# A change to a kernel

A Trainium2 kernel in raw Bass. Each change is traced through the code before it is run; then its result is given, and at the end why.

## The inputs

From the reference program:

~~~python
D_MODEL = 1024
BATCH = 1
SEQ = 256
DEPTH = 2
CHUNK = 64
GDN_HEADS = 8
GDN_DK = 128
GDN_DV = 128
GDN_CONV = 4
GDN_QK = GDN_HEADS * GDN_DK
GDN_V = GDN_HEADS * GDN_DV
GDN_IN = 2 * GDN_QK + 2 * GDN_V + 2 * GDN_HEADS
GDN_DT_MIN = 1e-3
GDN_DT_MAX = 1e-1
S5_GROUP = 16
S5_GROUPS = D_MODEL // S5_GROUP
S5_STATE = 64
S5_DT_MIN = 1e-3
S5_DT_MAX = 1e-1
D_FF = 11 * D_MODEL // 4
N_EXPERTS = 8
TOP_K = 2
D_FF_EXPERT = D_FF // 2
N_EVEN = (DEPTH + 1) // 2
N_ODD = DEPTH // 2
ALPHA = (2 * DEPTH) ** 0.25
BETA_INIT = (8 * DEPTH) ** -0.25
LN_EPS = 1e-5
NORM_EPS = 1e-6
DEPTH_2 = 1
PLE_DIM = 256
CONV_WIDTH = D_MODEL // 2
CONV_HEADS = 8
CONV_K = 3
SGU_WIDTH = D_MODEL // 2
SGU_HEADS = 8
SGU_HEAD_DIM = SGU_WIDTH // SGU_HEADS
CHUNK_2 = 128
MIX_WIDTH = CONV_WIDTH + SGU_WIDTH
IN_PROJ_WIDTH = 3 * CONV_WIDTH + 2 * SGU_WIDTH
N_GROUPS = 4
EXPERTS_PER_GROUP = 8
TOP_K_INNER = 2
D_EXPERT = D_MODEL // 2
EPS = 1e-6
_drawn_inputs = setup_inputs
def setup_inputs(seed=0):
    out = dict(first_inputs(seed))
    for name, value in second_inputs(seed + 1).items():
        if name != "x":
            out[name + "_2"] = value
    return out
def setup_inputs(seed=0):
    import zlib
    import numpy as np
    out = dict(_drawn_inputs(seed))
    spreads = {}
    factors = {'gdn_norm_g': 2.873,
     's5_lam_re': 8.0,
     's5_b_re': 3.083,
     's5_c_re': 3.142,
     'moe_b_router': 8.0,
     'g_sgu_2': 3.185,
     'b_group_2': 6.615,
     'b_router_2': 3.582,
     'g_ple_2': 7.891}
    for name, (base, spread) in spreads.items():
        noise = np.random.default_rng([zlib.crc32(name.encode()), seed]).standard_normal(out[name].shape)
        drawn = base * np.exp(spread * noise) if base else spread * noise
        out[name] = jnp.asarray(drawn.astype(out[name].dtype))
    for name, factor in factors.items():
        out[name] = (out[name] * factor).astype(out[name].dtype)
    return out
~~~

## The kernel

This version passes the check below. Parts that the changes do not touch are left out, as marked.

~~~python
from contextlib import ExitStack
from typing import NamedTuple
import numpy as np
import concourse.bass as bass
from concourse import mybir
F32 = mybir.dt.float32
F32R = mybir.dt.float32r
I32 = mybir.dt.int32
U32 = mybir.dt.uint32
ALU = mybir.AluOpType
ACT = mybir.ActivationFunctionType
AX = mybir.AxisListType
P = 128
SEQ, D = 256, 1024
HALVES, DC = SEQ // P, D // P
# ... lines 16 to 22 stand in the diff
STEP = 2
NSTEP = SEQ // STEP
FF_E = 1408
FF_BLOCKS = (4, 4, 3)
EXPERTS, SLOTS1 = 8, 128
GROUPS2, PER_GROUP = 4, 8
EXPERTS2 = GROUPS2 * PER_GROUP
PACK, SLOTS2, FF2 = 2, 64, 512
PACKS = EXPERTS2 // PACK
CONV2_TAPS, CW, SGU_HEADS = 3, 512, 8
ALPHA = 4.0 ** 0.25
LN_EPS, NORM_EPS = 1e-5, 1e-6
UNIT = 4096
RING = 3
# ... lines 37 to 45 left out
        self.sem, self.n = sem, 0
# ... lines 47 to 50 left out
def program(nc, I, out, upto="all"):
    ctx = ExitStack()
    with ctx:
# ... lines 54 to 56 left out
        def sem(name):
            if name not in sems:
                sems[name] = ctx.enter_context(nc.semaphore(name))
            return sems[name]
        xres = sb("xres", [P, HALVES, D])
        consts = sb("consts", [P, 18, P])
# ... lines 63 to 69 left out
        bank = [psum[:, i, :] for i in range(8)]
# ... lines 71 to 86 left out
        stats = cs(HALVES, 2, 6)
        mv = cs(HALVES, 2)
        rstd = cs(HALVES, 1)
# ... lines 90 to 100 left out
        g_cols = cs(3, DC)
# ... lines 102 to 107 left out
        w_r2, b_r2 = cr(DC, GROUPS2 + EXPERTS2), cr(GROUPS2 + EXPERTS2)
# ... lines 109 to 111 left out
        with nc.sbuf_tensor("sb_ring", [P, RING, UNIT], F32) as ring, \
                nc.sbuf_tensor("sb_xT", [P, DC, SEQ], F32) as xT, \
                nc.sbuf_tensor("sb_lnp", [P, 2, D], F32) as lnp, \
                nc.sbuf_tensor("sb_work", [P, WORK], F32) as work:
            pass
        ring_r = sb("ring_r", [P, RING, UNIT], F32R)
        xT_r = sb("xT_r", [P, DC, SEQ], F32R)
        lnp_r = sb("lnp_r", [P, 2, D], F32R)
        with nc.sbuf_tensor("sb_below_k0", [P, K0_AT], F32), \
                nc.sbuf_tensor("sb_k0_r", [P, D], F32R) as k0_r, \
                nc.sbuf_tensor("sb_below_ffn", [P, FFN_R_AT - K0_AT - D], F32), \
                nc.sbuf_tensor("sb_ffn_r", [P, 3 * D + 2 * SEQ], F32R) as ffn_r:
            pass
        with nc.sbuf_tensor("sb_below_gx", [P, GX_AT], F32), \
                nc.sbuf_tensor("sb_gx_r", [P, 4 * D], F32R) as gx_r, \
                nc.sbuf_tensor("sb_below_gw", [P, GW_AT - GX_AT - 4 * D], F32), \
                nc.sbuf_tensor("sb_gw_r", [P, 3, D], F32R) as gw_r:
# ... lines 129 to 134 left out
        S5_TMP, X2_AT, EXTRA_AT = 21664, 3 * D, 17920
# ... lines 136 to 139 left out
        x2_low = rounded("x2_low", X2_AT, DC, SEQ)
        y2_low = rounded("y2_low", X2_AT + DC * SEQ, DC, SEQ)
        ple_high = rounded("ple_high", EXTRA_AT, 3, D)
        ple_low = rounded("ple_low", 0, DC, SEQ)
        y2_high = rounded("y2_high", X2_AT + 2 * DC * SEQ, DC, SEQ)
# ... lines 145 to 151 stand in the diff
        out_even = rounded("out_even", XN_AT, 2, D)
        selT_packs = rounded("selT_packs", SEL_AT + 2 * HALVES * P + SEQ + 512, 2, SEQ)
# ... lines 154 to 156 left out
        with nc.sbuf_tensor("sb_spare", [P, UNIT], F32) as spare:
            pass
        s5_in_high = sb("s5_in_high", [P, 4, D], F32R)
        def bc(ap, axis, n):
            a = ap.unsqueeze(axis)
            shape = list(a.shape)
            shape[axis] = n
            return a.to_broadcast(shape)
# ... lines 165 to 170 left out
        x6_high, x6_low = x1_high, lnp_r
# ... lines 172 to 174 left out
        dve_link = Chain(sem("dve_link"))
        NLOADS = 10
        def phase(n):
            return 4 * (1 + BARRIERS.index(n))
        def phase_end(eng, n):
            eng.drain().then_inc(sem("phase_done"), 1)
            eng.wait_ge(sem("phase_done"), phase(n))
        def mm(o, lhsT, rhs, start=True, stop=True, **kw):
            return nc.tensor.matmul(o, lhsT, rhs, start=start, stop=stop, **kw)
        TSTAGE = {0: 0, 1: 1, 2: 2, 4: 3, 5: 4, 6: 5}
        D_S5IN, D_GLU, D_WIN2, D_WOUT2, D_PLE, D_END = 0, 8, 24, 44, 52, 60
        WOUT2_ORDER = ((0, 0), (0, 1), (1, 0), (1, 1), (0, 2), (0, 3), (1, 2), (1, 3))
# ... lines 187 to 199 left out
        def dn_piece(tile, p):
            u, i = dn_place(p)
            w = tile[:, u % RING, :].rearrange("p (k n) -> p k n", k=DC)
            return w[:, :, i * P:(i + 1) * P] if dn_columns(p) else w[:, 2 * i:2 * i + 2, :]
        def dn_buffer(p):
            t = s5_in_high if p < D_GLU else glu_high if p < D_WIN2 else mix_high if p < D_PLE else ple_high
            return t[:, p % 3, :].rearrange("p (k n) -> p k n", k=DC if dn_columns(p) else 2)
# ... lines 207 to 209 left out
                act.wait_ge(sem("dense_used"), p - 2)
# ... lines 211 to 214 left out
             .then_inc(sem("dense_low"), 1)
        def dn_columns_tensor(pe, p, o, xh, xlo):
            pe.wait_ge(sem("dense_low"), p + 1)
            wh_, wl_ = dn_buffer(p), dn_piece(ring_r, p)
# ... lines 219 to 222 left out
            ins.then_inc(sem("dense_used"), 1)
        def dn_rows_tensor(pe, p, o, xh, xlo):
            pe.wait_ge(sem("dense_low"), p + 1)
            i = dn_place(p)[1]
            wh_, wl_ = dn_buffer(p), dn_piece(ring_r, p)
            for h in range(HALVES):
                t = slice(h * P, (h + 1) * P)
                for k in range(2):
                    kk = 2 * i + k
                    mm(o[h], xh[:, kk, t], wh_[:, k, :], kk == 0, False)
                    mm(o[h], xlo[:, kk, t], wh_[:, k, :], False, False)
                    ins = mm(o[h], xh[:, kk, t], wl_[:, k, :], False, kk == DC - 1)
            ins.then_inc(sem("dense_used"), 1)
        def norm_stats(v, n, y, h, j, ins):
            dve_link(v, ins)
            ins = v.bn_stats(stats[:, h, j, :], y[:, h, 512 * j:512 * j + 512])
            if j == 1:
                row_moments(v, n, h, ins)
# ... lines 241 to 244 left out
        def row_moments(v, n, h, ins):
            dve_link(v, ins)
            dve_link(v, v.bn_aggr(mv[:, h, :], stats[:, h, :, :].rearrange("p a b -> p (a b)")))
            if n >= 4:
                dve_link(v, v.scalar_tensor_tensor(mv[:, h, 1:2], mv[:, h, 0:1], mv[:, h, 0:1], mv[:, h, 1:2], ALU.mult, ALU.add))
            dve_link(v, v.tensor_scalar(rtmp[:, h, :], mv[:, h, 1:2], LN_EPS if n < 4 else NORM_EPS, None, ALU.add))
            v.reciprocal(rtmp[:, h, :], rtmp[:, h, :]).then_inc(sem("var_inv"), 1)
        def rows_at(n):
            return 4 * ROWS_WRITTEN.index(n)
# ... lines 254 to 261 left out
                v.wait_ge(sem("rstd_ready"), 2 * n + h + 1)
                for f in quarters:
                    v.scalar_tensor_tensor(xn[:, h, f], xn[:, h, f], rstd[:, h, :], lnp[:, 1, f], ALU.mult, ALU.add)\
                     .then_inc(sem("rows_normed"), 1)
                return
            v.wait_ge(sem("rstd_ready"), 2 * n + h + 1)
            if n < 7:
                v.tensor_scalar(xn[:, h, :], y[:, h, :], rstd[:, h, :], None, ALU.mult).then_inc(sem("rows_normed"), 2)
            else:
                v.scalar_tensor_tensor(xn[:, h, :], y[:, h, :], rstd[:, h, :], lnp[:, 0, :], ALU.mult, ALU.mult)\
                 .then_inc(sem("rows_normed"), 2)
        def norm_vector(v, n, y, xn):
            for h in range(HALVES):
                norm_half(v, n, y, xn, h)
            v.wait_ge(sem("rows_normed"), rows_at(n) + 4)
        def norm_scalar(act, n):
            for h in range(HALVES):
                norm_root(act, n, h)
        def norm_root(act, n, h):
            act.wait_ge(sem("var_inv"), 2 * n + h + 1)
            act.activation(rstd[:, h, :], rtmp[:, h, :], ACT.Sqrt).then_inc(sem("rstd_ready"), 1)
        def turn_bank(n, h, q):
            return bank[2 * h + q if n == 0 else 4 + 2 * h + q]
        def turn_half(pe, n, xn, h):
            for q in range(2):
                rows = max(m for m in ROWS_WRITTEN if m <= n)
                pe.wait_ge(sem("rows_normed"), rows_at(rows) + 2 * h + (q + 1 if rows < 4 else 2))
                for c in range(4):
                    ins = pe.transpose(turn_bank(n, h, q)[:, c * P:(c + 1) * P],
                                       xn[:, h, (4 * q + c) * P:(4 * q + c + 1) * P], ident)
                ins.then_inc(sem("turned"), 1)
# ... lines 293 to 297 left out
            pe.wait_ge(sem("xT_ready"), 4 * (t + 1))
            if n in (0, 1):
                pe.wait_ge(sem("xl_ready"), 4 * (n + 1))
        def turn_evacuate(eng, n, gain, dst=None):
            for h in range(HALVES):
                turn_half_evacuate(eng, n, gain, dst, h)
# ... lines 304 to 306 left out
                eng.wait_ge(sem("turned"), 4 * t + 2 * h + q + 1)
# ... lines 308 to 313 left out
                ins.then_inc(sem("xT_ready"), 1)
# ... lines 315 to 325 left out
        S = cw(HEADS, P)
# ... lines 327 to 337 left out
        def bank3(b):
            return bank[b][:, :].rearrange("p (i c) -> p i c", i=HD)
# ... lines 340 to 394 left out
        def gdn_tensor(pe):
            for c in range(QKV):
# ... lines 397 to 399 left out
                wh_, wl_, o = gd_buffer(c), gd_piece(ring_r, c), bank[c % 4][:, 0:SEQ]
# ... lines 401 to 409 left out
            for j in range(2):
                if j == 1:
                    pe.wait_ge(sem("gates_vector"), 2)
                for i in range(4):
                    s = QKV + 4 * j + i
                    gd_split(pe, s)
                    wh_, wl_ = gd_buffer(s), gd_piece(ring_r, s)
                    for h in range(HALVES):
                        o, t = bank[4 + 2 * j + h][:, :], slice(h * P, (h + 1) * P)
                        for k in range(2):
                            kk = 2 * i + k
# ... lines 421 to 450 left out
            for G in range(NGRP):
# ... lines 452 to 468 left out
                for i in range(HD):
                    for c, r in enumerate(CH):
                        kk = kT[:, h0 + i, h * P + CHUNK * c:h * P + CHUNK * (c + 1)]
# ... lines 472 to 834 left out
                    v.wait_ge(sem("xT_ready"), 2 * h + q + 1)
# ... lines 836 to 913 left out
        def ffn_tensor(pe):
# ... lines 915 to 938 left out
            for h in range(HALVES):
                t = slice(h * P, (h + 1) * P)
                for s in range(FF_LAST, FF_PIECES):
# ... lines 942 to 945 left out
                    wh_, wl_, hh, hl = ff_buffer(s), ff_piece(ring_r, s), ff_hh[:, f % 3, :], ff_hl[:, f % 3, :]
# ... lines 947 to 998 left out
        def ffn_vector(v):
# ... lines 1000 to 1017 left out
            for h in range(HALVES):
                v.wait_ge(sem("ffn_used"), FF_LAST + h + 1)
                for j in range(2):
                    xs = xres[:, h, 512 * j:512 * j + 512]
# ... lines 1022 to 1027 left out
                    v.wait_ge(sem("xT_ready"), 4 + 2 * h + q + 1)
# ... lines 1029 to 1242 left out
                act.wait_ge(sem("dense_used"), D_S5IN + c + 1)
# ... lines 1244 to 1258 left out
                    act.wait_ge(sem("dense_used"), D_GLU + 8 * j + 8)
# ... lines 1260 to 1268 left out
        def s5_vector(v):
# ... lines 1270 to 1280 left out
            def summed(z):
                B = rotb[z % 2]
                v.wait_ge(sem("s5_pre"), z + 1)
                v.tensor_tensor(B[:, 0], B[:, 0], B[:, 1], ALU.add)
                v.tensor_tensor(B[:, 2], B[:, 2], B[:, 3], ALU.subtract).then_inc(sem("s5_turned"), 1)
# ... lines 1286 to 1334 left out
            for j in range(2):
                for h in range(HALVES):
# ... lines 1337 to 1339 left out
                    xs = xres[:, h, 512 * j:512 * j + 512]
# ... lines 1341 to 1355 left out
        ew = Carver(work, 0, WORK)
        xeT = ew(DC, P)
        assert ew.at == SEL_AT
        sel = ew(HALVES, P)
        selg = ew(HALVES, P)
        selT = ew(SEQ)
        e_silu = [ew(512) for _ in range(2)]
        e_hid = ew(512)
        assert ew.at == TURNED_AT
# ... lines 1365 to 1373 stand in the diff
        topi = ew(HALVES, 8)
        oh = ew(2, HALVES, 8)
        gw = ew(HALVES, 8)
        ohG = ew(HALVES, 4)
        gexp = ew(HALVES, 4)
        mask1, comb1 = ew(HALVES, EXPERTS), ew(HALVES, EXPERTS)
# ... lines 1380 to 1393 left out
        def logits_tensor(pe, n):
            t, m = TSTAGE[n], 0 if n == 2 else 1
            w, ne = (w_r1, w_r2)[m], (EXPERTS, GROUPS2 + EXPERTS2)[m]
            pe.wait_ge(sem("router_loaded"), 64)
            for h in range(HALVES):
                pe.wait_ge(sem("xT_ready"), 4 * t + 2 * h + 2)
                for k in range(DC):
                    ins = mm(bank[h][0:ne, 0:P], w[:, k, :], xT[:, k, h * P:(h + 1) * P], k == 0, k == DC - 1)
                ins.then_inc(sem("logits_ps"), 1)
            for h in range(HALVES):
                pe.wait_ge(sem("logitsT_done"), 2 * m + h + 1)
                ins = pe.transpose(bank[2][:, ne * h:ne * (h + 1)], lgT[0:ne, h * P:(h + 1) * P], ident[0:ne, 0:ne])
            ins.then_inc(sem("logits_ps"), 1)
        def logits_scalar(act, n):
            m = 0 if n == 2 else 1
            ne = (EXPERTS, GROUPS2 + EXPERTS2)[m]
            for h in range(HALVES):
                act.wait_ge(sem("logits_ps"), 3 * m + h + 1)
                act.activation(lgT[0:ne, h * P:(h + 1) * P], bank[h][0:ne, 0:P], ACT.Copy).then_inc(sem("logitsT_done"), 1)
# ... lines 1413 to 1438 left out
        moe_end = ew.at
# ... lines 1440 to 1512 left out
        def moe1_tensor(pe):
# ... lines 1514 to 1538 left out
            def up(e, name, o):
                n = FF_BLOCKS[int(name[1])] * P
                slots = slice(P * (e % 2), P * (e % 2) + P)
                for ab in range(2):
                    i = 2 * M1_STREAM.index(name) + ab
                    pe.wait_ge(sem("m1_split"), NH * e + i + 1)
                    for k in range(DC // 2):
                        kk = DC // 2 * ab + k
# ... lines 1547 to 1574 left out
            pe.wait_ge(sem("rows_split"), 1)
# ... lines 1576 to 1633 left out
        def moe1_scalar(act):
# ... lines 1635 to 1642 left out
            def outputs(e):
                if e < EXPERTS:
                    act.wait_ge(ped, M1_PE[e - 1, "d2b"])
                for i in range(2):
                    if e == EXPERTS:
                        act.wait_ge(ped, M1_PE[LAST_EXPERT, ("d2a", "d2b")[i]])
                    act.activation(OUT_HIGH[(e - 1) % 2][:, 512 * i:512 * i + 512], bank[4 + i][:, :], ACT.Copy,
                                   scale=gate_slot[:, (e - 1) % 2:(e - 1) % 2 + 1]).then_inc(step, 1)
# ... lines 1651 to 1658 left out
            def turned(e, b):
                act.wait_ge(ped, M1_PE[e, f"t{b}"])
                act.activation(hth[:, b % 2, 0:FF_BLOCKS[b], :], bank3(6 if b == 0 else 7)[:, 0:FF_BLOCKS[b], :], ACT.Copy)\
                   .then_inc(step, 1)
            act.activation(x1_high[:, :, :], xres[:, :, :], ACT.Copy).then_inc(sem("rows_high"), 1)
# ... lines 1664 to 1711 left out
        def moe1_vector(v):
# ... lines 1713 to 1715 left out
            v.wait_ge(sem("logits_ps"), 3)
# ... lines 1717 to 1721 left out
            v.wait_ge(sem("rows_high"), 1)
            v.tensor_tensor(x1_low, xres[:, :, :], x1_high[:, :, :].bitcast(F32), ALU.subtract).then_inc(sem("rows_split"), 1)
# ... lines 1724 to 1743 left out
            def combined(e, *parts):
                for i in parts:
                    v.wait_ge(ped, M1_PE[e, f"c{i}"])
                    xs = xres[:, i // 2, 512 * (i % 2):512 * (i % 2) + 512]
# ... lines 1748 to 1758 left out
            def turned(e, b):
                n = FF_BLOCKS[b]
                v.wait_ge(actd, M1_ACT[e, f"th{b}"])
                v.tensor_tensor(htl[:, b % 2, 0:n, :], bank3(6 if b == 0 else 7)[:, 0:n, :],
                                hth[:, b % 2, 0:n, :].bitcast(F32), ALU.subtract).then_inc(step, 1)
# ... lines 1764 to 1828 left out
        M2_RING = {6: U_MOE2 - 3, 7: U_MOE2 - 2, 8: U_MOE2 - 1}
# ... lines 1830 to 1870 left out
        def packs_bank(i, first):
            return bank[(6, 7, 3, 2 if first else 6)[i]]
# ... lines 1873 to 1878 stand in the diff
                for c in range(2):
                    d = slice((2 * i + c) * P, (2 * i + c + 1) * P)
                    for h in range(HALVES):
                        mm(o[:, 2 * P * c:2 * P * (c + 1)], x6_high[:, h, d], sel_pair[:, h, :], h == 0, False)
                        ins = mm(o[:, 2 * P * c:2 * P * (c + 1)], x6_low[:, h, d], sel_pair[:, h, :], False, h == HALVES - 1)
# ... lines 1884 to 1904 left out
            def down_last():
                units = [unit(LAST_PACK, UP_UNITS + j).rearrange("p (e c n) -> p e c n", e=PACK, c=DOWN_C) for j in range(DOWN_UNITS)]
                for n in range(2):
                    for c in range(4):
                        for e in range(PACK):
                            r = slice(SLOTS2 * e, SLOTS2 * (e + 1))
                            ins = mm(bank[4 + n][r, :], e_hidT[:, c, r], units[c // DOWN_C][:, e, c % DOWN_C, 512 * n:512 * n + 512],
                                     c == 0, c == 3)
# ... lines 1913 to 1925 stand in the diff
                up(g, 1)
                if g > 0:
# ... lines 1928 to 1965 left out
                for c in range(4):
                    w = unit(g, UP_UNITS + c // DOWN_C).rearrange("p (e c n) -> p e c n", e=PACK, c=DOWN_C)
                    for n in range(2):
                        for e in range(PACK):
                            r = slice(SLOTS2 * e, SLOTS2 * (e + 1))
                            ins = mm(bank[4 + n][r, :], e_hidT[:, c, r], w[:, e, c % DOWN_C, 512 * n:512 * n + 512], c == 0, c == 3)
                    ins.then_inc(step, 1)
            flag = over_flag(pe, 1)
# ... lines 1974 to 1983 stand in the diff
                act.wait_ge(ped, M2_PE[g, f"x{i}"])
                for c in range(2):
                    q = 2 * i + c
                    ins = act.activation(xe_packs[q // 4][:, q % 4, :], packs_bank(i, g < 0)[:, 2 * P * c:2 * P * (c + 1)], ACT.Copy,
                                         scale=g_cols[:, 1, q:q + 1])
                ins.then_inc(step, 1)
            def outputs(g):
# ... lines 1991 to 1993 left out
                for i in range(2):
                    if g == PACKS:
# ... lines 1996 to 2002 stand in the diff
                if g > 0:
                    outputs(g)
# ... lines 2005 to 2008 left out
                if even:
                    act.wait_ge(ped, M2_PE[g, "st"])
                    act.activation(selT_packs[:, :, :], bank[3][:, :].rearrange("p (o t) -> p o t", o=2), ACT.Copy).then_inc(step, 1)
                    act.wait_ge(ped, M2_PE[g, "gs"])
                    act.activation(gate_slot, bank[6][:, 0:2], ACT.Copy).then_inc(step, 1)
                if more:
                    for i in range(4):
# ... lines 2016 to 2026 stand in the diff
            dve_link(v, v.tensor_tensor(ohG[:, :, :], bc(iota[:, 0:GROUPS2], 1, HALVES),
                                        topi[:, :, 0:1].to_broadcast([P, HALVES, GROUPS2]), ALU.is_equal))
            in_group = ohG[:, :, :].unsqueeze(3).to_broadcast(by_group)
            own_logits = comb2[:, :, :].rearrange("p h (g e) -> p h g e", g=GROUPS2)
            dve_link(v, v.tensor_tensor(own_logits, lg[:, :, GROUPS2:GROUPS2 + EXPERTS2].rearrange("p h (g e) -> p h g e", g=GROUPS2),
                                        in_group, ALU.mult))
            dve_link(v, v.tensor_reduce(lgE[:, :, :], comb2[:, :, :].rearrange("p h (g e) -> p h e g", g=GROUPS2), AX.X, ALU.add))
            pick_vector(v, lgE)
# ... lines 2035 to 2042 stand in the diff
                ins = v.tensor_scalar(rank2[:, 0:PACKS, h, :], mask2[:, h, :].rearrange("p (g e) -> p g e", e=PACK), 1.0, None, ALU.subtract)
            dve_link(v, ins)
# ... lines 2045 to 2057 left out
            def combined(g):
                for i in range(4) if g < PACKS else (0, 2, 1, 3):
                    v.wait_ge(ped, M2_PE[g, f"c{i}"])
                    xs = xres[:, i // 2, 512 * (i % 2):512 * (i % 2) + 512]
                    v.tensor_tensor(xs, xs, combine_bank(i), ALU.add).then_inc(step, 1)
# ... lines 2063 to 2194 left out
        def overflow_vector(v, n, flag=None):
# ... lines 2196 to 2198 left out
            with v.If((over_flag(v, n) if flag is None else flag) == 1):
                v.tensor_scalar(iota_over, iota, float(OVER_FIRST[n] + 1), None, ALU.add).then_inc(step, 1)
                with v.Fori(0, OVER_EXPERTS[n]) as it:
# ... lines 2202 to 2208 left out
                    for b, nch in enumerate(OVER_BLOCKS[n]):
# ... lines 2210 to 2213 left out
                        v.tensor_copy(e_hidT[:, 0:nch, :], bank3(2)[:, 0:nch, :]).then_inc(step, 1)
# ... lines 2215 to 2223 left out
        NC2 = CW // P
# ... lines 2225 to 2232 left out
        r_cols, r_cols2 = mw(SEQ), mw(SEQ)
        vst = mw(HALVES, 6)
# ... lines 2235 to 2244 stand in the diff
        assert mw.at <= EXTRA_AT, mw.at
        ple_g = ug.rearrange("p a b -> p (a b)")[:, 0:512]
        ple_t = vg.rearrange("p a b -> p (a b)")[:, 0:512]
        def x2_round(act, n):
            t = TSTAGE[n]
            for h in range(HALVES):
                for q in range(2):
                    o = (slice(None), slice(4 * q, 4 * q + 4), slice(h * P, (h + 1) * P))
                    act.wait_ge(sem("xT_ready"), 4 * t + 2 * h + q + 1)
                    act.activation(xT_r[o], x2_whole[o], ACT.Copy).then_inc(sem("x_rounded"), 1)
        def x2_split(v, n, *halves):
            m = 0 if n == 4 else 1
            for h in halves or range(HALVES):
                for q in range(2):
                    o = (slice(None), slice(4 * q, 4 * q + 4), slice(h * P, (h + 1) * P))
                    v.wait_ge(sem("x_rounded"), 10 * m + 2 * h + q + 1)
                    v.tensor_tensor(x2_low[o], x2_whole[o], xT_r[o].bitcast(F32), ALU.subtract).then_inc(sem("x_split"), 1)
        def mix2_tensor(pe):
            pe.wait_ge(sem("x_split"), 4)
            for j in range(3):
# ... lines 2265 to 2267 left out
                if j == 0:
# ... lines 2269 to 2271 left out
                    ins.then_inc(sem("side_ps"), 1)
            for j in range(2):
                if j == 1:
                    pe.wait_ge(sem("c_done"), NC2)
                o = tuple(bank[6 + h if j == 0 else h][:, :] for h in range(HALVES))
                if j == 0:
                    pe.wait_ge(sem("side_kept"), 2)
                for i in range(4):
                    dn_rows_tensor(pe, D_WIN2 + 12 + 4 * j + i, o, xT_r, x2_low)
            def mixed():
                pe.wait_ge(sem("z2_done"), NC2)
# ... lines 2283 to 2295 left out
            pe.wait_ge(sem("x_split"), 4 + NC2)
            for p, (j, i) in enumerate(WOUT2_ORDER):
                if p == 2:
                    mixed()
                    pe.wait_ge(sem("gelu2_done"), HALVES)
                if p == 3:
# ... lines 2302 to 2316 stand in the diff
        def mix2_scalar(act):
            mix2_loads(act)
            for c in range(NC2):
                dn_high(act, D_WIN2 + 3 + c)
                if c == 0:
                    norm_scalar(act, 4)
                act.wait_ge(sem("dense_used"), D_WIN2 + 2 * (c // 2) + 2)
                act.activation(cT[:, c, :], bank[c // 2][:, SEQ * (c % 2):SEQ * (c % 2) + SEQ], ACT.Copy).then_inc(sem("c_done"), 1)
            for p in range(D_WIN2 + 7, D_WIN2 + 17):
                dn_high(act, p)
            for c in range(NC2):
                act.wait_ge(sem("conv2_done"), c + 1)
                act.activation(y2_high[:, c, :], ycT[:, c, :], ACT.Copy).then_inc(sem("x_rounded"), 1)
            dn_high(act, D_WIN2 + 17)
            dn_high(act, D_WIN2 + 18)
            for j in range(2):
                for h in range(HALVES):
                    act.wait_ge(sem("dense_used"), D_WIN2 + 16 + 4 * j)
                    act.activation((ug, vg)[j][:, h, :], bank[6 + h if j == 0 else h][:, :], ACT.Gelu_apprx_tanh,
                                   scale=rstd[:, h, :]).then_inc(sem("gelu2_done"), 1)
# ... lines 2337 to 2342 left out
            for p in range(D_WOUT2 + 2, D_WOUT2 + 6):
                dn_high(act, p)
            for h in range(HALVES):
                act.wait_ge(sem("ys_ps"), h + 1)
# ... lines 2347 to 2357 stand in the diff
            dn_low(v, D_WIN2 + 3)
            for h in range(HALVES):
                v.wait_ge(sem("rstd_ready"), 2 * 4 + h + 1)
                v.tensor_scalar(r_diag[:, h, :], ident, rstd[:, h, :], None, ALU.mult).then_inc(sem("mix2_operand"), 1)
            v.memset(zT[:, :, 0:CONV2_TAPS - 1], 0.0)
            v.wait_ge(sem("mix2_loaded"), 32)
            v.tensor_tensor(wsT[:, :, :], wsT[:, :, :], bc(upto_t, 1, SGU_HEADS), ALU.mult).then_inc(sem("mix2_operand"), 1)
            for p in range(D_WIN2 + 4, D_WIN2 + 8):
                dn_low(v, p)
            v.wait_ge(sem("side_ps"), 1)
            v.tensor_copy(r_cols, bank[6][:, 0:SEQ]).then_inc(sem("side_kept"), 1)
            v.wait_ge(sem("side_kept"), 1)
            v.tensor_tensor(r_cols2, r_cols, bank[6][:, 0:SEQ], ALU.mult).then_inc(sem("side_kept"), 1)
            for c in range(NC2):
                dn_low(v, D_WIN2 + 8 + c)
                v.wait_ge(sem("c_done"), c + 1)
                v.wait_ge(sem("side_kept"), 2)
                dve_link(v, v.tensor_tensor(cT[:, c, :], cT[:, c, :], r_cols2, ALU.mult))
                v.wait_ge(sem("dense_used"), D_WIN2 + NC2 + 2 * (c // 2) + 2)
                v.tensor_tensor(zT[:, c, CONV2_TAPS - 1:], cT[:, c, :], bank[2 + c // 2][:, SEQ * (c % 2):SEQ * (c % 2) + SEQ],
                                ALU.mult).then_inc(sem("z2_done"), 1)
            v.wait_ge(sem("z2_done"), NC2)
            for c in range(NC2):
# ... lines 2381 to 2386 left out
                v.wait_ge(sem("dense_used"), D_WIN2 + 2 * NC2 + 2 * (c // 2) + 2)
# ... lines 2388 to 2390 left out
            for c in range(NC2):
                v.wait_ge(sem("x_rounded"), 4 + c + 1)
                v.tensor_tensor(y2_low[:, c, :], ycT[:, c, :], y2_high[:, c, :].bitcast(F32), ALU.subtract).then_inc(sem("x_split"), 1)
# ... lines 2394 to 2411 left out
            for p in range(D_WOUT2 + 3, D_WOUT2 + 6):
                dn_low(v, p)
            for h in range(HALVES):
                v.wait_ge(sem("x_rounded"), 8 + h + 1)
                v.tensor_tensor(y2_low[:, NC2:, h * P:(h + 1) * P], bank3(h), y2_high[:, NC2:, h * P:(h + 1) * P].bitcast(F32),
# ... lines 2417 to 2441 stand in the diff
        def sums_tensor(pe):
            for i in QUARTERS:
                pe.wait_ge(sem("m2_dve"), M2_DVE[PACKS, f"c{i}"])
                for c in range(4):
                    ins = pe.transpose(combine_bank(i)[:, c * P:(c + 1) * P],
                                       xres[:, i // 2, 512 * (i % 2) + c * P:512 * (i % 2) + (c + 1) * P], ident)
                ins.then_inc(sem("turned"), 1)
        def sums_evacuate(v):
            for m, i in enumerate(QUARTERS):
                v.wait_ge(sem("turned"), 4 * TSTAGE[6] + m + 1)
                v.tensor_tensor(quarter(ple_whole, i), combine_bank(i).rearrange("p (c t) -> p c t", c=4),
                                bc(g_cols[:, 2, 4 * (i % 2):4 * (i % 2) + 4], 2, P), ALU.mult).then_inc(sem("xT_ready"), 1)
        def sums_round(act):
            for m, i in enumerate(QUARTERS):
                act.wait_ge(sem("xT_ready"), 4 * TSTAGE[6] + m + 1)
                act.activation(quarter(xT_r, i), quarter(ple_whole, i), ACT.Copy).then_inc(sem("x_rounded"), 1)
        def sums_split(v):
            for m, i in enumerate(QUARTERS):
                v.wait_ge(sem("x_rounded"), 10 + m + 1)
                v.tensor_tensor(quarter(ple_low, i), quarter(ple_whole, i), quarter(xT_r, i).bitcast(F32), ALU.subtract)\
                 .then_inc(sem("x_split"), 1)
        def ple_tensor(pe):
            pe.wait_ge(sem("x_split"), 14)
# ... lines 2465 to 2467 left out
        def ple_scalar(act):
# ... lines 2469 to 2473 left out
            for i in range(4):
                act.wait_ge(sem("dense_used"), D_PLE + 4 + 4 * (i // 2))
                if i >= 1:
                    act.wait_ge(sem("ple_done"), i)
                act.activation(ple_g, bank[4 + i][:, :], ACT.Sigmoid, scale=rstd[:, i % 2, :]).then_inc(sem("ple_sig"), 1)
            norm_scalar(act, 7)
        def ple_vector(v):
            v.wait_ge(sem("dense_low"), D_PLE + 2)
# ... lines 2482 to 2486 left out
            v.wait_ge(sem("side_kept"), 2 + 4)
            for i in range(4):
# ... lines 2489 to 2493 left out
                xs = xres[:, h, 512 * j:512 * j + 512]
# ... lines 2495 to 2497 left out
        LAST = {"gdn": 1, "ffn": 2, "s5": 3, "moe1": 4, "mix2": 5, "moe2": 6, "all": 7}[upto]
# ... lines 2499 to 2501 left out
        def _(sp):
# ... lines 2503 to 2507 left out
            def released(u):
                if u < 0:
                    return
                if u < U_Z:
                    sp.wait_ge(sem("qkv_ps"), 4 * (u + 1))
                elif u < U_WOUT:
                    sp.wait_ge(sem("z_ps"), 2 * (u - U_Z + 1))
                elif u < U_FFN:
                    sp.wait_ge(sem("wout_ps"), 3 + u - U_WOUT)
                elif u < U_S5IN:
                    last = max(s for s in range(FF_PIECES) if ff_unit(s) == u)
                    sp.wait_ge(sem("ffn_used"), last + 1 if last < FF_LAST else FF_PIECES)
                elif u < U_GLU:
                    sp.wait_ge(sem("dense_used"), D_S5IN + 4 * (u - U_S5IN + 1))
                elif u < U_MOE1:
                    sp.wait_ge(sem("dense_used"), D_GLU + 4 * (u - U_GLU + 1))
                elif u < U_WIN2:
                    sp.wait_ge(sem("m1_split"), 2 * (u - U_MOE1 + 1))
                elif u < U_WOUT2:
                    sp.wait_ge(sem("dense_used"), D_WIN2 + 4 * (u - U_WIN2 + 1))
                elif u < U_MOE2:
                    sp.wait_ge(sem("dense_used"), D_WOUT2 + 6 + 2 * (u - U_WOUT2))
# ... lines 2530 to 2550 left out
            if LAST >= 2:
                for u in range(U_FFN, U_S5IN):
                    e, i = divmod(u - U_FFN, 9)
                    if u == U_FFN + RING:
                        sp.wait_ge(sem("phase_done"), phase(1))
# ... lines 2556 to 2583 left out
            def pack_load(n):
                g, j = divmod(n, UNITS_PACK)
                src = I["moe2_up"][g, j] if j < UP_UNITS else I["moe2_down"][g, j - UP_UNITS]
                sp.dma_start(home2(n), src).then_inc(sem(f"m2_loaded{n % HOMES2}"), 16)
            if LAST >= 5:
                dense_phase(U_WIN2, 5)
                dense_phase(U_WOUT2, 2)
                sp.wait_ge(sem("phase_done"), phase(4))
# ... lines 2592 to 2605 stand in the diff
                    pack_load(n)
                overflow_sync(sp, 1)
            if LAST >= 7:
                for u in (U_PLE + 1, U_PLE + 2):
                    home = [i for i in M2_RING if M2_RING[i] % RING == u % RING][0]
# ... lines 2611 to 2614 left out
            for h in range(HALVES):
                sp.wait_ge(sem("rows_normed"), rows_at(nst) + 2 * h + 2)
# ... lines 2617 to 2619 left out
        def _(pe):
# ... lines 2621 to 2626 left out
            if LAST >= 3:
# ... lines 2628 to 2630 left out
                phase_end(pe, 3)
            if LAST >= 4:
                moe1_tensor(pe)
                overflow_tensor(pe, 0)
                turn_tensor(pe, 4, xres)
# ... lines 2636 to 2642 stand in the diff
            if LAST >= 7:
                ple_tensor(pe)
        @block.scalar
        def _(act):
# ... lines 2647 to 2653 left out
            if LAST >= 4:
# ... lines 2655 to 2657 left out
                    dn_high(act, p)
                norm_scalar(act, 3)
                x2_round(act, 4)
# ... lines 2661 to 2667 stand in the diff
                for p in range(D_PLE, D_PLE + 2):
                    dn_high(act, p)
                sums_round(act)
                dn_high(act, D_PLE + 2)
            if LAST >= 7:
                ple_scalar(act)
        @block.vector
        def _(v):
# ... lines 2676 to 2682 left out
            if LAST >= 4:
                flag = moe1_vector(v)
                overflow_vector(v, 0, flag)
                for h in range(HALVES):
                    row_sums(v, 3, xres, h)
                for h in range(HALVES):
                    norm_half(v, 3, xres, xres, h)
                turn_evacuate(v, 4, g_cols[:, 0, :], x2_whole)
                x2_split(v, 4, 1)
# ... lines 2692 to 2698 stand in the diff
                sums_split(v)
            if LAST >= 7:
                ple_vector(v)
        @block.gpsimd
        def _(g):
            gdn_gpsimd(g)
            phase_end(g, 1)
            if LAST >= 3:
                phase_end(g, 3)
            if LAST >= 4:
                for p in range(D_WIN2, D_WIN2 + 3):
# ... lines 2710 to 2717 stand in the diff
def kernel(**inputs):
    import concourse.bacc as _bacc
# ... lines 2720 to 2722 left out
    I = {name: nc.dram_tensor(name, a.shape, F32, kind="ExternalInput").ap() for name, a in arrays.items()}
# ... lines 2724 to 2826 left out
~~~

## The check

Each version is built for the chip and then run in the instruction-level simulator with its race detector on. The run must end, and the outputs must be finite and agree with the reference within bounds. A version can fail by a data race, a semaphore race, a deadlock, NaN or inf, wrong values, a read of memory that it has not written, or a refusal by the build. The simulator fills memory that was never written with NaN and refuses most reads of bytes that still belong to an earlier tile.

## Change 1, to the kernel above

~~~diff
--- before.py
+++ after.py
@@ -16,7 +16,7 @@
 HEADS, CHUNK = 8, 64
 QKV = 3 * HEADS
 TAPS = 4
-BARRIERS = (1, 3, 4, 5, 6)
+BARRIERS = (1, 3, 4)
 ROWS_WRITTEN = (0, 1, 2, 3, 5, 7)
 S5_GROUPS, S5_STATE, S5_CH = 64, 64, 16
 PAIRS = S5_GROUPS // 2
@@ -145,7 +145,7 @@
         SEL_AT = DC * P
         TURNED_AT = SEL_AT + 2 * HALVES * P + SEQ + 3 * 512
         OUT_AT = TURNED_AT + 4 * P
-        XN_AT = OUT_AT + D + HALVES * D
+        XN_AT = OUT_AT + D
         sel_pair = rounded("sel_pair", SEL_AT, HALVES, 2 * P)
         selT_pair = rounded("selT_pair", TURNED_AT, 2, SEQ)
         out_odd = rounded("out_odd", OUT_AT, D)
@@ -1365,9 +1365,9 @@
         e_hidT = ew(4, P)
         assert ew.at == OUT_AT
         e_out = ew(D)
-        yacc = ew(HALVES, D)
         assert ew.at == XN_AT
         xn = ew(HALVES, D)
+        emb = ew(HALVES, D)
         lg = ew(HALVES, 40)
         lgE = ew(HALVES, 8)
         top = ew(HALVES, 8)
@@ -1873,6 +1873,8 @@
         xe_packs = [xeT.rearrange("p c s -> p (c s)").rearrange("p (c s) -> p c s", c=4), e_out.rearrange("p (c s) -> p c s", c=4)]
         def moe2_tensor(pe):
             rank_tensor(pe, 1, mask2, EXPERTS2)
+            pe.wait_ge(sem("side_kept"), 2 + 1)
+            emb_tensor(pe, 1, 0)
             step, actd, dved = sem("m2_pe"), sem("m2_act"), sem("m2_dve")
             def dispatch(i, first=False):
                 o = packs_bank(i, first)
@@ -1913,13 +1915,17 @@
                         if c % 2 == 1:
                             ins.then_inc(step, 1)
             pe.wait_ge(dved, M2_DVE[-1, "s1"])
-            pe.wait_ge(sem("rows_split"), 2)
+            pe.wait_ge(sem("rows_split"), 1 + HALVES)
             for i in range(4):
                 dispatch(i, True)
+            pe.wait_ge(sem("side_kept"), 2 + 2)
+            emb_tensor(pe, 1, 1)
             for g in range(PACKS):
                 even, more = g % 2 == 0, g % 2 == 1 and g < LAST_PACK
                 if even:
                     pe.wait_ge(actd, M2_ACT[g - 1, "xh3"])
+                if g == 0:
+                    pe.wait_ge(sem("side_kept"), 2 + 4)
                 if g > 0:
                     pe.wait_ge(dved, M2_DVE[g - 1, "h"])
                 up(g, 0)
@@ -1974,10 +1980,15 @@
             combine(LAST_PACK)
             return flag
         def moe2_scalar(act):
-            act.activation(x6_high[:, :, :], xn[:, :, :], ACT.Copy).then_inc(sem("rows_high"), 1)
+            act.wait_ge(sem("logits_ps"), 3 + HALVES)
+            for h in range(HALVES):
+                act.wait_ge(sem("rstd_ready"), 2 * 5 + h + 1)
+                act.activation(x6_high[:, h, :], xres[:, h, :], ACT.Copy, scale=rstd[:, h, :]).then_inc(sem("rows_high"), 1)
             act.wait_ge(sem("group_max"), 1)
             for h in range(HALVES):
                 act.activation(gexp[:, h, :], lg[:, h, 0:GROUPS2], ACT.Exp, bias=gw[:, h, 4:5]).then_inc(sem("group_exp"), 1)
+            emb_scalar(act, 0, 0)
+            emb_scalar(act, 0, 1)
             top2_scalar(act, 1)
             step, ped, dved = sem("m2_act"), sem("m2_pe"), sem("m2_dve")
             def gathered(g, i):
@@ -1996,7 +2007,10 @@
                         act.wait_ge(ped, M2_PE[LAST_PACK, ("d1", "d3")[i]])
                     act.activation(out_even[:, 0, 512 * i:512 * i + 512], bank[4 + i][:, :], ACT.Copy,
                                    scale=gate_slot[:, (g - 1) % 2:(g - 1) % 2 + 1]).then_inc(step, 1)
+            emb_scalar(act, 1, 0)
             for i in range(4):
+                if i == 2:
+                    emb_scalar(act, 1, 1)
                 gathered(-1, i)
             for g in range(PACKS):
                 even, more = g % 2 == 0, g % 2 == 1 and g < LAST_PACK
@@ -2016,11 +2030,16 @@
                         gathered(g, i)
             outputs(PACKS)
         def moe2_vector(v):
-            v.memset(lgE[:, :, GROUPS2:8], -3.0e38)
-            v.wait_ge(sem("logits_ps"), 6)
-            logits = bank[2][:, 0:HALVES * (GROUPS2 + EXPERTS2)].rearrange("p (h e) -> p h e", h=HALVES)
-            v.tensor_tensor(lgE[:, :, 0:GROUPS2], logits[:, :, 0:GROUPS2], bc(b_r2[:, 0:GROUPS2], 1, HALVES), ALU.add)
-            dve_link(v, v.tensor_tensor(lg[:, :, 0:GROUPS2 + EXPERTS2], logits, bc(b_r2, 1, HALVES), ALU.add))
+            for h in range(HALVES):
+                logits = bank[2 + h][:, 0:GROUPS2 + EXPERTS2]
+                v.wait_ge(sem("logits_ps"), 3 + h + 1)
+                v.wait_ge(sem("rstd_ready"), 2 * 5 + h + 1)
+                if h == 0:
+                    v.memset(lgE[:, :, GROUPS2:8], -3.0e38)
+                v.scalar_tensor_tensor(lgE[:, h, 0:GROUPS2], logits[:, 0:GROUPS2], rstd[:, h, :], b_r2[:, 0:GROUPS2],
+                                       ALU.mult, ALU.add)
+                ins = v.scalar_tensor_tensor(lg[:, h, 0:GROUPS2 + EXPERTS2], logits, rstd[:, h, :], b_r2, ALU.mult, ALU.add)
+            dve_link(v, ins)
             top_vector(v, lgE)
             v.tensor_scalar(gw[:, :, 4:5], top[:, :, 0:1], -1.0, None, ALU.mult).then_inc(sem("group_max"), 1)
             by_group = [P, HALVES, GROUPS2, PER_GROUP]
@@ -2035,8 +2054,10 @@
             dve_link(v, v.tensor_tensor(topi[:, :, :], oh[:, 0], oh[:, 1], ALU.add))
             v.tensor_tensor(mask2[:, :, :].rearrange("p h (g e) -> p h g e", g=GROUPS2),
                             topi[:, :, :].unsqueeze(2).to_broadcast(by_group), in_group, ALU.mult).then_inc(sem("mask_ready"), 1)
-            v.wait_ge(sem("rows_high"), 2)
-            v.tensor_tensor(x6_low[:, :, :], xn[:, :, :], x6_high[:, :, :].bitcast(F32), ALU.subtract).then_inc(sem("rows_split"), 1)
+            for h in range(HALVES):
+                v.wait_ge(sem("rows_high"), 1 + h + 1)
+                v.scalar_tensor_tensor(x6_low[:, h, :], xres[:, h, :], rstd[:, h, :], x6_high[:, h, :].bitcast(F32),
+                                       ALU.mult, ALU.subtract).then_inc(sem("rows_split"), 1)
             v.wait_ge(sem("mask_ready"), 3)
             rank_vector(v, 1, EXPERTS2, mask2)
             for h in range(HALVES):
@@ -2235,10 +2256,8 @@
         vmv = mw(HALVES, 2)
         vrs = mw(HALVES, 1)
         SD = CW // SGU_HEADS
-        assert moe_end + 2 * D + 2 * SEQ <= moe_end + NC2 * (3 * SEQ + CONV2_TAPS - 1)
-        w_ple = work[:, moe_end:moe_end + 2 * D].rearrange("p (k n) -> p k n", k=2)
-        pT = work[:, moe_end + 2 * D:moe_end + 2 * D + 2 * SEQ].rearrange("p (k t) -> p k t", k=2)
-        emb = yacc
+        w_ple = work[:, X2_AT:X2_AT + 2 * D].rearrange("p (k n) -> p k n", k=2)
+        pT = consts[:, 3:7, :].rearrange("p a b -> p (a b)").rearrange("p (k t) -> p k t", k=2)
         ple_whole = work[:, 0:DC * SEQ].rearrange("p (k t) -> p k t", k=DC)
         x2_whole = work[:, X2_AT:X2_AT + DC * SEQ].rearrange("p (k t) -> p k t", k=DC)
         assert X2_AT + 3 * DC * SEQ <= moe_end and s5_tmp_at == S5_TMP, (moe_end, s5_tmp_at)
@@ -2302,15 +2321,45 @@
                     gates_turned()
                 if p == 4:
                     pe.wait_ge(sem("x_split"), 8 + HALVES)
-                dn_rows_tensor(pe, D_WOUT2 + p, (bank[4 + 2 * j][:, :], bank[5 + 2 * j][:, :]), y2_high, y2_low)
+                if p < 6:
+                    dn_rows_tensor(pe, D_WOUT2 + p, (bank[4 + 2 * j][:, :], bank[5 + 2 * j][:, :]), y2_high, y2_low)
+            def last_rows(h):
+                t = slice(h * P, (h + 1) * P)
+                for p in (6, 7):
+                    if h == 0:
+                        pe.wait_ge(sem("dense_low"), D_WOUT2 + p + 1)
+                    wh_, wl_, i = dn_buffer(D_WOUT2 + p), dn_piece(ring_r, D_WOUT2 + p), WOUT2_ORDER[p][1]
+                    for k in range(2):
+                        kk = 2 * i + k
+                        mm(bank[6 + h][:, :], y2_high[:, kk, t], wh_[:, k, :], False, False)
+                        mm(bank[6 + h][:, :], y2_low[:, kk, t], wh_[:, k, :], False, False)
+                        ins = mm(bank[6 + h][:, :], y2_high[:, kk, t], wl_[:, k, :], False, kk == DC - 1)
+                ins.then_inc(sem("dense_used"), 1)
+            def turned(h, q):
+                pe.wait_ge(sem("rows_normed"), rows_at(5) + 2 * q + h + 1)
+                for c in range(4):
+                    ins = pe.transpose(bank[4 + 2 * q + h][:, c * P:(c + 1) * P],
+                                       xres[:, h, 512 * q + c * P:512 * q + (c + 1) * P], ident)
+                ins.then_inc(sem("turned"), 1)
+            NE2 = GROUPS2 + EXPERTS2
+            def logits(h, q):
+                pe.wait_ge(sem("xT_ready"), 4 * TSTAGE[5] + 2 * q + h + 1)
+                for k in range(4 * q, 4 * q + 4):
+                    ins = mm(bank[2 + h][:, 0:NE2], xT[:, k, h * P:(h + 1) * P], w_r2[:, k, :], k == 0, k == DC - 1)
+                if q == 1:
+                    ins.then_inc(sem("logits_ps"), 1)
+            last_rows(0)
+            turned(0, 0)
+            turned(1, 0)
+            last_rows(1)
+            turned(0, 1)
+            logits(0, 0)
+            turned(1, 1)
+            logits(0, 1)
+            logits(1, 0)
+            logits(1, 1)
             emb_tensor(pe, 0, 0)
             emb_tensor(pe, 0, 1)
-            turn_half(pe, 5, xn, 0)
-            emb_tensor(pe, 1, 0)
-            turn_half(pe, 5, xn, 1)
-            emb_tensor(pe, 1, 1)
-            pe.wait_ge(sem("side_kept"), 2 + 4)
-            logits_tensor(pe, 5)
         def mix2_loads(act):
             for name, dst in (("wsT", wsT), ("g_sgu", g_sgu)):
                 act.dma_start(dst, I[name]).then_inc(sem("mix2_loaded"), 16)
@@ -2347,11 +2396,7 @@
                 act.activation(y2_high[:, NC2:, h * P:(h + 1) * P], bank3(h), ACT.Copy).then_inc(sem("x_rounded"), 1)
             for p in range(D_WOUT2 + 6, D_PLE):
                 dn_high(act, p)
-            norm_root(act, 5, 0)
-            emb_scalar(act, 0)
-            norm_root(act, 5, 1)
-            emb_scalar(act, 1)
-            logits_scalar(act, 5)
+            norm_scalar(act, 5)
         def mix2_vector(v):
             for h in range(HALVES):
                 row_sums(v, 4, xres, h)
@@ -2417,25 +2462,40 @@
                                 ALU.subtract).then_inc(sem("x_split"), 1)
             for p in range(D_WOUT2 + 6, D_PLE):
                 dn_low(v, p)
-            for j in range(2):
-                for h in range(HALVES):
-                    v.wait_ge(sem("dense_used"), D_WOUT2 + 6 + 2 * j)
-                    xs = xres[:, h, 512 * j:512 * j + 512]
-                    ins = v.tensor_tensor(xs, xs, bank[4 + 2 * j + h][:, :], ALU.add)
-                    norm_stats(v, 5, xres, h, j, ins)
-            norm_vector(v, 5, xres, xn)
-            turn_evacuate(v, 5, g_cols[:, 1, :])
+            def summed(h, j):
+                v.wait_ge(sem("dense_used"), D_WOUT2 + 6 + (h + 1) * j)
+                xs = xres[:, h, 512 * j:512 * j + 512]
+                v.tensor_tensor(xs, xs, bank[4 + 2 * j + h][:, :], ALU.add).then_inc(sem("rows_normed"), 1)
+            def moments(h, j):
+                v.wait_ge(sem("rows_normed"), rows_at(5) + 2 * j + h + 1)
+                return v.bn_stats(stats[:, h, j, :], xres[:, h, 512 * j:512 * j + 512])
+            def evacuated(h, q):
+                v.wait_ge(sem("turned"), 4 * TSTAGE[5] + 2 * q + h + 1)
+                v.tensor_tensor(xT[:, 4 * q:4 * q + 4, h * P:(h + 1) * P], bank3(4 + 2 * q + h),
+                                bc(g_cols[:, 1, 4 * q:4 * q + 4], 2, P), ALU.mult).then_inc(sem("xT_ready"), 1)
+            summed(0, 0)
+            summed(1, 0)
+            moments(0, 0)
+            moments(1, 0)
+            summed(0, 1)
+            row_moments(v, 5, 0, moments(0, 1))
+            evacuated(0, 0)
+            evacuated(1, 0)
+            summed(1, 1)
+            evacuated(0, 1)
+            ins = moments(1, 1)
+            evacuated(1, 1)
+            row_moments(v, 5, 1, ins)
         def late_loads(act):
             act.dma_start(lnp[:, 0, :], I["g_final"]).then_inc(sem("lnp_loaded"), 16)
         def emb_tensor(pe, j, h):
             pe.wait_ge(sem("p_loaded"), 32)
             for k in range(2):
-                ins = mm(bank[2 * j + h][:, :], pT[:, k, h * P:(h + 1) * P], w_ple[:, k, 512 * j:512 * j + 512], k == 0, k == 1)
+                ins = mm(bank[4 + h][:, :], pT[:, k, h * P:(h + 1) * P], w_ple[:, k, 512 * j:512 * j + 512], k == 0, k == 1)
             ins.then_inc(sem("side_ps"), 1)
-        def emb_scalar(act, j):
-            for h in range(HALVES):
-                act.wait_ge(sem("side_ps"), 1 + 2 * j + h + 1)
-                act.activation(emb[:, h, 512 * j:512 * j + 512], bank[2 * j + h][:, :], ACT.Copy).then_inc(sem("side_kept"), 1)
+        def emb_scalar(act, j, h):
+            act.wait_ge(sem("side_ps"), 1 + 2 * j + h + 1)
+            act.activation(emb[:, h, 512 * j:512 * j + 512], bank[4 + h][:, :], ACT.Copy).then_inc(sem("side_kept"), 1)
         QUARTERS = (0, 2, 1, 3)
         def quarter(t, i):
             return t[:, 4 * (i % 2):4 * (i % 2) + 4, P * (i // 2):P * (i // 2) + P]
@@ -2592,14 +2652,16 @@
                 for n in range(4):
                     pack_load(n)
             if LAST >= 6:
-                sp.wait_ge(sem("x_split"), 4 + NC2)
+                sp.wait_ge(sem("dense_used"), D_WOUT2)
                 sp.dma_start(w_ple, I["w_ple"].rearrange("p (k n) -> p k n", k=2)).then_inc(sem("p_loaded"), 16)
                 sp.dma_start(pT, I["pT"]).then_inc(sem("p_loaded"), 16)
-                for n in M2_RING:
+                released(M2_RING[6])
+                pack_load(6)
+                sp.wait_ge(sem("x_split"), 8 + HALVES)
+                for n in (4, 5):
+                    pack_load(n)
+                for n in (7, 8):
                     released(M2_RING[n])
-                    pack_load(n)
-                sp.wait_ge(sem("phase_done"), phase(5))
-                for n in (4, 5):
                     pack_load(n)
                 for n in range(HOMES2, UNITS2):
                     unit_read(n - HOMES2)
@@ -2636,7 +2698,6 @@
                 phase_end(pe, 4)
             if LAST >= 5:
                 mix2_tensor(pe)
-                phase_end(pe, 5)
             if LAST >= 6:
                 overflow_tensor(pe, 1, moe2_tensor(pe))
                 sums_tensor(pe)
@@ -2661,7 +2722,6 @@
                 phase_end(act, 4)
             if LAST >= 5:
                 mix2_scalar(act)
-                phase_end(act, 5)
             if LAST >= 6:
                 moe2_scalar(act)
                 overflow_scalar(act, 1)
@@ -2692,7 +2752,6 @@
                 phase_end(v, 4)
             if LAST >= 5:
                 mix2_vector(v)
-                phase_end(v, 5)
             if LAST >= 6:
                 overflow_vector(v, 1, moe2_vector(v))
                 sums_evacuate(v)
@@ -2710,8 +2769,6 @@
                     dn_low(g, p)
                 x2_split(g, 4, 0)
                 phase_end(g, 4)
-            if LAST >= 5:
-                phase_end(g, 5)
             if LAST >= 6:
                 for p in range(D_PLE, D_PLE + 2):
                     dn_low(g, p)
~~~

### Trace

Step 1. The hunks in order.
- `BARRIERS` loses 5 and 6. `phase()` indexes it.
- `XN_AT` drops by 2048 floats. `yacc` goes, and `emb` is carved after `xn`.
- `moe2_tensor`: `emb_tensor(1,0)` after the rank, `emb_tensor(1,1)` after dispatch, banks 4 and 5; `rows_split` target 3; `side_kept` waits 3, 4, 6.
- `moe2_scalar`: `x6_high` from `xres` times `rstd`; four `emb_scalar` calls.
- `moe2_vector`: logits from banks 2 and 3, scaled by `rstd`; `x6_low` per half.
- `w_ple` moves to `X2_AT`, `pT` to `consts[:, 3:7]`.
- `mix2_tensor`, `mix2_scalar`, `mix2_vector`: last output rows per half, raw rows turned, token-major logits.
- SP loads reordered; every `phase_end(…, 5)` removed.

Step 2. Layout. `SEL_AT`=1024, `TURNED_AT`=1024+512+256+1536=3328, `OUT_AT`=3840, `XN_AT`=4864. So `xn` is 4864–6912, `emb` 6912–8960, and `lg` starts at 8960. Before, `yacc` and `xn` filled the same 4096 floats, so `lg` has not moved and `assert ew.at == XN_AT` holds. `out_even` is now 4864–6912. It does not touch `emb`, so PLE embeddings survive the packs.

Step 3. Can `emb` or `lg` land on live mix2 data? `y2_low` is 5120–7168 and `y2_high` 7168–9216. `emb_scalar(0,0)` waits `side_ps` 2, which comes from a matmul issued after `last_rows(1)`. The Trainium skill's TensorE page says MATMULs complete in program order, so all y2 reads are over. The `lgE` memset sits behind `logits_ps` 4, whose matmul also follows `last_rows(1)`.

Step 4. `w_ple` is 3072–5120, over `x2_low` and `x2_whole`. SP waits `dense_used` ≥ `D_WOUT2`=44, which means all twenty WIN2 pieces are consumed; those are the last printed readers of `x2_low`. `y2_low` begins at 5120. In moe2 the later writers over `w_ple` are `e_hid`, `e_hidT`, `e_out` and `out_even`. `e_out` is `xe_packs[1]`, written by `gathered(-1,2)`. Directly before it, `emb_scalar(act, 1, 1)` waits `side_ps` 1+2+1+1=5, the fourth emb product. `e_hid` follows `up(0)`, behind `side_kept` 6. The sel writes stay under 1792 and `selT_packs` is 2304–2816. No overlap in time.

Step 5. `pT` covers consts slots 3 to 6. Their owners are in left-out lines. `upto_t`, if among them, is read by the vector before `dn_low(v, D_WIN2 + 4)`, hence before 44. Whether the rank needs a slot among 3–6 is not printed; this stays open.

Step 6. Row chain. `rows_at(5)`=16. `summed` runs (0,0),(1,0),(0,1),(1,1), giving 17, 18, 19, 20. `turned` waits 16+2q+h+1 = 17, 18, 19, 20 in the same mapping. `dense_used`: six pieces reach 50, `last_rows(0)` 51, `last_rows(1)` 52. `summed` waits 50, 50, 51, 52. Bank 6 is complete at 51 and bank 7 at 52. Banks 6 and 7 were started by p=2,3 at `kk == 0`, and `last_rows` adds kk 4..7 with start False. Transposes between them hit only banks 0, 1, 4 and 5, so bits in 6 and 7 stand.

Step 7. Does count 51 release something `last_rows(1)` still needs? `dn_high` waits p−2, so piece 53 may pass at 51, but that writes `ple_high` at `EXTRA_AT`, issued after moe2. SP's ring release uses 50 for the first WOUT2 unit (j=0 pieces by `WOUT2_ORDER`, as in the old formula) and 52 for the second. Nothing is freed early.

Step 8. Deadlock walk. PE: `last_rows(0)`, then waits 17 and 18, which the vector gives from 50 alone. `last_rows(1)` then raises 52. Vector: `summed(0,1)` at 51, `evacuated(0,0)` on `turned` 17, `evacuated(1,0)` on 18, `summed(1,1)` at 52, `evacuated(0,1)` on 19. PE `turned(0,1)` needs 19, already posted. `logits` waits 17, 19, 18, 20 of `xT_ready` against order 17–20. It runs through.

Step 9. Statistics. `row_moments(v, 5, 1, ins)` hangs its link on `moments(1,1)` although `evacuated(1,1)` was emitted later; the increment still sits on the bn_stats, and the link wait precedes `bn_aggr`. Stats of j=0 are earlier on the in-order vector queue. `var_inv` 11 and 12 match `2 * 5 + h + 1`.

Step 10. Arithmetic. `xT` holds raw rows times gain; the logits are linear, so rstd times logits plus `b_r2` equals the old value. Operands: one PSUM input, a [P,1] scalar, one SBUF input, which is legal. Output `[tokens, 36]` uses lhsT `xT[:, k, …]`, matching the layout `logits[:, 0:GROUPS2]`. `x6_high`+`x6_low` is xres·rstd, as `xn` was.

Step 11. `x6_high` may alias `xT`; its address is left out. The act waits `logits_ps` 3+2=5, after every read of `xT`. `rows_high` becomes 2, 3 and `rows_split` 2, 3, matching the waits.

Step 12. Emb banks. Bank 4 held `turned(0,0)`; `logits(1,1)` waits `xT_ready` 20, so it is evacuated before `emb_tensor(0,0)`. `emb_tensor(1,0)` waits `side_kept` 3, `emb_tensor(1,1)` 4; `down` waits behind 6. `side_ps` 2..5 and `side_kept` 3..6 line up. `rank_tensor` runs while act may read banks 4 and 5; its bank is left out. Dispatch takes 6, 7, 3, 2, after logits were read.

Step 13. Could emb waits circle? Act needs `side_ps` 2, 3 before `top2_scalar`; PE issues both before the rank. Act needs 4 before `gathered`; PE gives it after the rank, on `side_kept` 3. Act needs 5 after `gathered(-1,1)`; the four first dispatches use separate banks, so PE gets there. No cycle.

Step 14. Homes 4 and 5 now load at `x_split` 10 = 4+4+2. `home2` is left out. If they lie in the mix area, the last split reads `bank3(h)`, whose inputs are consumed, and mix2 then mainly uses y2, weights, xres, `xT` and the row statistics. Gpsimd's `dn_low` for `D_PLE` now starts unbarriered; its waits are left out, though act produces those highs only after moe2.

Step 15. Weighing. No printed line gives a fault. The riskiest new access is `gathered(-1,2)` writing `e_out` over `w_ple`, closed by the `side_ps` 5 wait in `emb_scalar(act, 1, 1)`. What remains are unseen places: the rank's bank, consts slots 3–6, and the homes; a fault there would most likely show as a race. The forecast is a pass.

Verdict before the run: it passes the check (chance of passing: 77 in 100).

### Result

The version passed the check. It also gave the right result on a Trainium2 chip.

## Why change 1 passed

A near version failed with a data race:

~~~text
RaceCondition: Single-core race (core 0)
READ(sb_small) without proper synchronization with prior op WRITE(sb_small) which is Activation instruction #665, but this READ is only synchronized with Activation instructions through #664.
Prior Instruction I-11613 : ACT Activation wait:S[var_inv]>=11 out=[dt.float32@sb_small_set+28:[[1400, 128], [1, 1]]] in=[dt.float32@sb_small_set+30:[[1400, 128], [1, 1]], 0, 1, 0] func=ActivationFunctionType.Sqrt  update:S[rstd_ready]++1
[cut]
~~~

From that version to this one:

~~~diff
--- before.py
+++ after.py
@@ -1983,4 +1983,5 @@
             act.wait_ge(sem("logits_ps"), 3 + HALVES)
             for h in range(HALVES):
+                act.wait_ge(sem("rstd_ready"), 2 * 5 + h + 1)
                 act.activation(x6_high[:, h, :], xres[:, h, :], ACT.Copy, scale=rstd[:, h, :]).then_inc(sem("rows_high"), 1)
             act.wait_ge(sem("group_max"), 1)
~~~

The easiest place to break is the new operand `scale=rstd[:, h, :]` in `moe2_scalar`. Before the change, `x6_high` was rounded from the finished `xn`. Now ScalarE reads `rstd`, which the same engine writes in `norm_scalar(act, 5)` just before.

The line that keeps it right is `act.wait_ge(sem("rstd_ready"), 2 * 5 + h + 1)`, which waits for 11 and 12. The Sqrt activations post these counts on completion.

The near version lacks only that line. Its remaining wait, `logits_ps` at 3+2=5, does not cover the statistics: the logits matmuls read raw rows in `xT`, and `rstd` is applied later. The message names the writer, a Sqrt with `wait:S[var_inv]>=11`, which is half 0 of norm 5, and says the READ is synchronized only through Activation #664, while the writer is #665. The reader is not named; likely it is the half-0 `x6_high` activation.

The deciding rule comes from the message and a skill page: issue order on ScalarE or VectorE does not order a read after a write. The Trainium skill's VectorE page measures a stale `scale` operand on ScalarE, there for an accumulator output with no semaphore between. The near version on a chip: not run.

The trace in hindsight. The forecast was right, but the decisive hazard was never tested. Steps 10 and 11 treat `x6_high` as arithmetic and as an alias of `xT`, citing only `logits_ps` 5. Neither tests the same-engine read of `rstd` or cites the `rstd_ready` wait, and step 15 ranks `gathered(-1,2)` as riskiest instead.

Step 6 is false in "started by p=2,3 at `kk == 0`": `WOUT2_ORDER` gives (1, 0) at p=2 and (1, 1) at p=3, so only p=2 has kk 0; p=3 adds kk 2 and 3.

Steps 5, 11, 12 and 14 leave consts slots 3 to 6, the `x6_high` address, the rank's bank and the homes open on left-out lines. The pass shows no fault in the checked run. Step 9 rests on the left-out body of `Chain`.

To carry over. When a change folds a per-partition factor into a ScalarE activation as `scale`, check for a semaphore wait on the factor's completion, even when ScalarE itself wrote it just before and another wait already stands in front.
